# A change to a kernel

A Trainium2 kernel in raw Bass. Each change is traced through the code before it is run; then its result is given, and at the end why.

## The inputs

From the reference program:

~~~python
D_MODEL = 1024
BATCH = 1
SEQ = 1024
DEPTH = 2
DEC_BATCH = 8
DEC_SEQ = 8
PAST_LEN = 2048
PAGE_SIZE = 128
HEAD_DIM = 64
N_HEADS_A = 8
N_KV_A = 2
N_HEADS_B = 8
N_KV_B = 8
N_ATTN_HEADS = N_HEADS_A + N_HEADS_B
WINDOW_A = 128
DILATED_BRANCHES = ((128, 1), (512, 4), (2048, 16))
WINDOW_B = 2048
BLK = 128
POOL_WINDOWS = (2, 4, 8, 16)
N_POOL_GROUPS = 4
POOL_GROUP = D_MODEL // N_POOL_GROUPS
POOL_CTX = 15
D_FF = 4 * D_MODEL
N_ATTN_LAYERS = (DEPTH + 1) // 2
N_POOL_LAYERS = DEPTH // 2
RMS_EPS = 1e-6
NEG = -1e30
Q_A = N_HEADS_A * HEAD_DIM
Q_B = N_HEADS_B * HEAD_DIM
KV_A_W = N_KV_A * HEAD_DIM
KV_B_W = N_KV_B * HEAD_DIM
D_IN = Q_A + Q_B + 2 * KV_A_W + 2 * KV_B_W
D_MIX = Q_A + Q_B
kernel_name = "hybrid_swa_sink_dilated_pool_decoder_step"
_drawn_inputs = setup_inputs
def setup_inputs(seed: int = 0) -> dict:
    key = jax.random.key(seed)
    ks = jax.random.split(key, 16)
    nrm = jax.random.normal
    f32 = jnp.float32
    buf_a = min(WINDOW_A, PAST_LEN)
    buf_b = min(WINDOW_B, PAST_LEN)
    return {
        'x_prompt': nrm(ks[0], (BATCH, SEQ, D_MODEL), f32),
        'x_sample': nrm(ks[1], (DEC_BATCH, DEC_SEQ, D_MODEL), f32),
        'cache_a_k': nrm(ks[2], (N_ATTN_LAYERS, DEC_BATCH, buf_a, N_KV_A, HEAD_DIM), f32),
        'cache_a_v': nrm(ks[3], (N_ATTN_LAYERS, DEC_BATCH, buf_a, N_KV_A, HEAD_DIM), f32),
        'cache_b_k': nrm(ks[4], (N_ATTN_LAYERS, DEC_BATCH, buf_b, N_KV_B, HEAD_DIM), f32),
        'cache_b_v': nrm(ks[5], (N_ATTN_LAYERS, DEC_BATCH, buf_b, N_KV_B, HEAD_DIM), f32),
        'state_pool': nrm(ks[6], (N_POOL_LAYERS, DEC_BATCH, POOL_CTX, D_MODEL), f32),
        'norm_g': 1.0 + 0.05 * nrm(ks[7], (DEPTH, 4, D_MODEL), f32),
        'attn_w_in': nrm(ks[8], (N_ATTN_LAYERS, D_MODEL, D_IN), f32) * D_MODEL ** -0.5,
        'attn_w_out': nrm(ks[9], (N_ATTN_LAYERS, D_MIX, D_MODEL), f32) * D_MIX ** -0.5,
        'attn_sinks': 0.5 * nrm(ks[10], (N_ATTN_LAYERS, N_HEADS_A), f32),
        'pool_w': nrm(ks[11], (N_POOL_LAYERS, N_POOL_GROUPS, POOL_GROUP, POOL_GROUP), f32) * POOL_GROUP ** -0.5,
        'pool_scale': 1.0 + 0.1 * nrm(ks[12], (N_POOL_LAYERS, D_MODEL), f32),
        'mlp_w1': nrm(ks[13], (DEPTH, D_MODEL, D_FF), f32) * D_MODEL ** -0.5,
        'mlp_w2': nrm(ks[14], (DEPTH, D_FF, D_MODEL), f32) * D_FF ** -0.5,
    }
def setup_inputs(seed=0):
    import zlib
    import numpy as np
    out = dict(_drawn_inputs(seed))
    spreads = {}
    factors = {}
    for name, (base, spread) in spreads.items():
        noise = np.random.default_rng([zlib.crc32(name.encode()), seed]).standard_normal(out[name].shape)
        drawn = base * np.exp(spread * noise) if base else spread * noise
        out[name] = __import__('jax').numpy.asarray(drawn.astype(out[name].dtype))
    for name, factor in factors.items():
        out[name] = (out[name] * factor).astype(out[name].dtype)
    return out
~~~

## The kernel

This version passes the check below. Parts that the changes do not touch are left out, as marked.

~~~python
from contextlib import ExitStack
from dataclasses import dataclass, field
import numpy as np
import concourse.bass as bass
from concourse import mybir
F32 = mybir.dt.float32
F32R = mybir.dt.float32r
BF16 = mybir.dt.bfloat16
ALU = mybir.AluOpType
ACT = mybir.ActivationFunctionType
AX = mybir.AxisListType
P = 128
D = 1024
KT = D // P
SEQ = 1024
NB = 8
# ... lines 17 to 19 left out
PT = SEQ // P
NT = PT + 1
TOKEN_CHUNKS = ((0, 384), (384, 384), (768, 320))
HD = 64
NH = 8
# ... lines 25 to 27 left out
FFB = 4
# ... lines 29 to 49 left out
def shape_constants():
# ... lines 51 to 56 left out
    for t in range(CT):
        pair, second = divmod(t, 2)
# ... lines 59 to 101 left out
class Core:
# ... lines 103 to 114 left out
    def at(self, name, offset, shape, dt=F32):
        return self.nc.alloc_sbuf_tensor_at(name, shape, dt, offset=offset)
    def sem(self, name):
        self.stage_sems.append(self.nc.alloc_semaphore(name=name))
# ... lines 119 to 131 left out
def token_rows(prompt, sample, t):
    if t < PT:
        return [(slice(0, P), prompt[t * P:(t + 1) * P, :])]
    return [(slice(0, P - NS), prompt[SEQ - (P - NS):SEQ, :]), (slice(P - NS, P), sample[0:NS, :])]
def stored_rows(prompt, sample, t):
    return token_rows(prompt, sample, t) if t < PT else token_rows(prompt, sample, t)[1:]
def root(core, pool, ms, rstd, shifted, ready, t):
    nc = core.nc
    col = slice(t, t + 1)
# ... lines 141 to 165 left out
class Turned:
    def __init__(self, core, tag, xn, ps, xT_hi, xT_lo):
        self.xn, self.ps, self.xT_hi, self.xT_lo = xn, ps, xT_hi, xT_lo
        self.turned = core.sem(tag + "turned")
        self.hi_done = core.sem(tag + "hi_done")
        self.lo_done = core.sem(tag + "lo_done")
    def wait_slot(self, dve, t):
        if t >= 2:
            dve.wait_ge(self.turned, t - 1)
    def turn(self, core, pe, pre, t):
        pe.wait_ge(pre.normed, t + 1)
        n = len(self.ps)
        if t >= n:
            pe.wait_ge(self.lo_done, t - n + 1)
# ... lines 180 to 182 left out
        last.then_inc(self.turned, 1)
    def take_hi(self, nc, act, t):
        act.wait_ge(self.turned, t + 1)
        c, new = new_columns(t)
        nc.scalar.activation(self.xT_hi[:, :, c], self.ps[t % len(self.ps)][:, :, new], ACT.Copy).then_inc(self.hi_done, 1)
    def take_lo(self, nc, dve, t):
        dve.wait_ge(self.hi_done, t + 1)
        c, new = new_columns(t)
        nc.vector.tensor_tensor(self.xT_lo[:, :, c], self.ps[t % len(self.ps)][:, :, new],
                                self.xT_hi[:, :, c].bitcast(F32), ALU.subtract).then_inc(self.lo_done, 1)
class In:
    XT_HI = (1 + NH // 2) * TOK * 4 + NT * (P + NH * HD) * 4
# ... lines 195 to 200 left out
class Attend:
    KEYS = In.XT_HI
    BIAS_HIGH = KEYS + CT * 2048
    PT = BIAS_HIGH + 3 * 4096
# ... lines 205 to 209 left out
    LEAST = In.K_ROWS
# ... lines 211 to 213 left out
class Sample:
# ... lines 215 to 219 left out
    KT = VA + 1024
# ... lines 221 to 228 left out
    PT = PA + 4 * P * 4
    PT_A = PT + (CT + 1) * P * 4
    SMALL = PT_A + 2 * NS * 4
    O = SMALL + 512
    END = O + 1024
assert Attend.BIAS_LOW + 5 * 4096 == Attend.BIAS_A and Attend.SPREAD + 4096 == In.K_ROWS
assert Sample.END <= 160 * 1024
@dataclass
class InProject:
# ... lines 238 to 242 left out
    lo_done: object
# ... lines 244 to 247 left out
def in_project(core, identity, x_src, gain, w_in, xT_hi, xT_lo, qT, kaT, kbT, v, outs):
    nc = core.nc
    W = 256
# ... lines 251 to 265 left out
    hi_done = core.sem("in_hi_done")
    lo_done = core.sem("in_lo_done")
# ... lines 268 to 280 left out
    FIRST, REST = slice(0, KT // 2), slice(KT // 2, KT)
    def k_store(n, t):
        rows = slice(0, P) if t < PT else slice(P - NS, P)
        if n == 0:
            if t < PT - 1:
                return None
            return (outs["prompt_a_k"] if t < PT else outs["sample_a_k"])[:, :], rows, slice(0, P)
        c = (n - 1) * W
        dst = outs["prompt_b_k"][t * P:(t + 1) * P, c:c + W] if t < PT else outs["sample_b_k"][:, c:c + W]
        return dst, rows, slice(0, W)
    stored_before = {}
    count = [0] * ks
    for i in range(NK * NT):
        stored_before[i] = count[i % ks]
        count[i % ks] += k_store(i // NT, i % NT) is not None
    arrived = [16 * sum(4 if chunks[j] < 2 else 1 for j in range(n % 2, n + 1, 2)) for n in range(len(chunks))]
    def sync(sp):
        def load_x(t):
            if t >= xs:
                sp.wait_ge(pre.normed, t - xs + 1)
            for rows, src in token_rows(*x_src, t):
                sp.dma_start(x[rows, t % xs, :], src).then_inc(x_in[t % xs], 16)
        load_x(0)
        sp.dma_start(pre.gain, gain.partition_broadcast(P)).then_inc(pre.gain_in, 16)
        for n, c in enumerate(chunks):
# ... lines 306 to 311 left out
            if n >= 2:
                sp.wait_ge(lo_done, n - 1)
# ... lines 314 to 320 left out
            for j in range(2):
                for half in range(2):
                    src = half * W + (2 * c + j) * HD
                    dst = (2 * j + half) * HD
                    sp.dma_start(raw[:, n % 2, :, dst:dst + HD],
                                 w_rows[:, :, src:src + HD]).then_inc(raw_in[n % 2], 16)
# ... lines 327 to 330 left out
    def scalar(act, leading_parts):
        def split(n):
# ... lines 333 to 337 left out
            nc.scalar.activation(w_hi[:, n % 2], raw[:, n % 2], ACT.Copy).then_inc(hi_done, 1)
# ... lines 339 to 341 left out
        def store_keys(i):
            if (piece := k_store(*divmod(i, NT))) is not None:
                dst, rows, cols = piece
# ... lines 345 to 352 left out
        nc.scalar.activation(w_hi[:, 0, REST], raw[:, 0, REST], ACT.Copy).then_inc(hi_done, 1)
# ... lines 354 to 388 left out
        for m in range(KT):
            act.wait_ge(q_ready, m + 1)
            for j, (c, w) in enumerate(TOKEN_CHUNKS):
# ... lines 392 to 403 left out
    def vector(dve):
        def lo(n):
            dve.wait_ge(hi_done, n + 1)
            nc.vector.tensor_tensor(w_lo[:, n % 2], raw[:, n % 2], w_hi[:, n % 2].bitcast(F32),
                                    ALU.subtract).then_inc(lo_done, 1)
# ... lines 409 to 415 left out
        nc.vector.tensor_tensor(w_lo[:, 0, FIRST], raw[:, 0, FIRST], w_hi[:, 0, FIRST].bitcast(F32),
                                ALU.subtract).then_inc(lo_first, 1)
        dve.wait_ge(hi_done, 1)
        nc.vector.tensor_tensor(w_lo[:, 0, REST], raw[:, 0, REST], w_hi[:, 0, REST].bitcast(F32),
                                ALU.subtract).then_inc(lo_done, 1)
# ... lines 421 to 424 left out
        def take_keys(i):
            n, t = divmod(i, NT)
# ... lines 427 to 435 left out
        for i in range(NT):
# ... lines 437 to 440 left out
            if i == 4:
                lo(1)
# ... lines 443 to 445 left out
        for n in range(NK):
# ... lines 447 to 449 left out
            lo(n + 2)
        for n in range(NK + 2, len(chunks)):
            lo(n)
    def tensor(pe):
# ... lines 454 to 465 left out
        for n in range(NKV):
            pe.wait_ge(lo_done, n + 1)
            for t in range(NT):
                i = n * NT + t
                if n == 0:
                    pe.wait_ge(tn.lo_done, t + 1)
# ... lines 472 to 474 left out
                for k in range(KT):
                    for a, b in ((xT_hi, w_hi), (xT_hi, w_lo), (xT_lo, w_hi)):
                        last = nc.tensor.matmul(core.ps[:, 6 + i % 2, 0:W], a[:, k, c:c + P], b[:, n % 2, k, :],
                                                start=(k == 0 and b is w_hi and a is xT_hi),
                                                stop=(k == KT - 1 and a is xT_lo))
# ... lines 480 to 484 left out
        for m in range(KT):
            n = NKV + m // 2
            pe.wait_ge(lo_done, n + 1)
# ... lines 488 to 491 left out
            for k in range(KT):
                for a, b in ((w_hi, xT_hi), (w_hi, xT_lo), (w_lo, xT_hi)):
                    lhs = a[:, n % 2, k, (m % 2) * P:(m % 2 + 1) * P]
                    for j, (c, w) in enumerate(TOKEN_CHUNKS):
                        last = nc.tensor.matmul(core.ps[:, 3 * (m % 2) + j, 0:w], lhs, b[:, k, c:c + w],
                                                start=(k == 0 and a is w_hi and b is xT_hi),
                                                stop=(k == KT - 1 and a is w_lo))
            last.then_inc(q_ready, 1)
    return InProject(sync, gpsimd, scalar, vector, tensor, lo_done, kv_taken, NKV * NT, q_ready, q_taken)
class Keys:
# ... lines 502 to 509 left out
    def pair(self, x):
        return self.tiles[:, 2 * x:2 * x + 2, :]
    def load(self, sp, b, x):
        sp.dma_start(self.pair(x).rearrange("p e c -> p (e c)"), cache_pair(self.cache["b_k"], b, x)).then_inc(
# ... lines 514 to 535 left out
def prompt_attention(core, inp, qT, qT_offset, kaT, kbT, v, prompt_bias, sinks, load_sample, q_b, q_a):
    nc = core.nc
    SB = 7
    LAG = 5
    WA, WB = 2 * P, SEQ
    HEADS = 2 * NH
# ... lines 542 to 553 left out
    least = core.at("pa_least", base + Attend.LEAST, [P, PT, HEADS])
    den = core.at("pa_den", base + Attend.LEAST + 512, [P, PT, HEADS])
    rden = core.at("pa_rden", base + Attend.LEAST + 1024, [P, NH * HD])
# ... lines 557 to 560 left out
    hi_done = core.sem("pa_hi_done")
    lo_done = core.sem("pa_lo_done")
    scored = core.sem("pa_scored")
    biased = core.sem("pa_biased")
    exped = core.sem("pa_exped")
    rden_ready = core.sem("pa_rden_ready")
    spread_ready = core.sem("pa_spread_ready")
    turned = core.sem("pa_turned")
    copied = [core.sem("pa_copied_act"), core.sem("pa_copied_dve")]
# ... lines 570 to 588 stand in the diff
    spread_index = [n for n in range(len(groups)) if is_spread(n)]
    def before(n):
        return sum(not is_spread(m) for m in range(n))
    of_pair = {}
    for n, (u, _, _) in enumerate(groups):
        of_pair.setdefault(u, []).append(n)
    def groups_at(step):
        u = step - LAG
        mine = of_pair.get(u - u % 2, [])
        cut = (len(mine) + 1) // 2
        return mine[cut:] if u % 2 else mine[:cut]
    STEPS = U + LAG
    step_of = {n: step for step in range(STEPS) for n in groups_at(step)}
    def batches_at(step):
        return [range(n, min(n + 2, len(groups))) for n in range(0, len(groups), 2)
                if step_of[min(n + 1, len(groups) - 1)] == step]
    def turned_after(u):
        return of_pair[u - u % 2][-1] + 1
    def score_chunks(u):
        w = n_tiles(u) * P
        left = w if w <= 512 else 384 if w <= 768 else 512
        chunks = [(512 - left, 0, left)]
        if w > left:
            chunks.append((512, left, w - left))
        return chunks
    def wide(u):
        return n_tiles(u) * P > 512
    def score_banks(u):
        return core.banks(2 * (u % 2), 2) if wide(u) else core.banks(2 * (u // 2 % 2) + u % 2, 1)
    def score_ps(u):
# ... lines 619 to 656 stand in the diff
        sp.dma_start(bias_a[:].rearrange("p h c -> p (h c)"), prompt_bias[:, 0:NH * WA]).then_inc(tables_in[0], 16)
        table_b = prompt_bias[:, NH * WA:].rearrange("p (h c) -> p h c", h=NH)
        sp.wait_ge(inp.q_ready, KT)
        for x, c in ((1, slice(WB - 2 * P, WB)), (2, slice(0, WB - 2 * P))):
            sp.dma_start(bias_low[:, :, c], table_b[:, 0:5, c]).then_inc(tables_in[x], 16)
# ... lines 662 to 674 stand in the diff
    def high_piece(n):
# ... lines 676 to 683 stand in the diff
                wait_for_scores(act, n)
                high_piece(n)
        def copy(n):
# ... lines 687 to 693 stand in the diff
                return
            m = before(n)
            if m >= 4:
                act.wait_ge(multiplied, m - 3)
# ... lines 698 to 704 stand in the diff
                    copy(n)
            if step < U:
                u = step
                i, j, half = parts_of(u)
                w = n_tiles(u) * P
                act.wait_ge(biased, u + 1)
                d = 2 * j + half
                row = probs[:, u % SB, 0:w + (j < 4)]
                nc.scalar.activation(row, row, ACT.Exp, bias=least[:, i, d:d + 1], scale=-1.0,
                                     accum_out=den[:, i, d:d + 1]).then_inc(exped, 1)
            high_parts(step)
    def vector(dve):
        def take_outputs(u):
# ... lines 718 to 726 stand in the diff
        dve.wait_ge(sink_in, 16)
        nc.vector.tensor_scalar(neg_sink[:], sink_b[:], -1.0, None, ALU.mult).then_inc(sink_ready, 1)
        dve.wait_ge(sink_ready, 1)
        dve.wait_ge(tables_in[0], 16)
        for step in range(STEPS + 1):
            if step < U:
                u = step
                i, j, half = parts_of(u)
# ... lines 735 to 737 left out
                dve.wait_ge(scored, u + 1)
                if u >= SB:
                    dve.wait_ge(turned, turned_after(u - SB))
                if j < 4:
                    table, start = bias_a[:, h, WA - w:], neg_sink[:, h:h + 1]
                    nc.vector.tensor_copy(probs[:, u % SB, w:w + 1], start)
                else:
                    if i in (0, 2) and d == NH:
                        dve.wait_ge(tables_in[1 + i // 2], 32)
# ... lines 747 to 760 stand in the diff
                    m = before(n)
                    if m >= 4:
                        dve.wait_ge(multiplied, m - 3)
# ... lines 764 to 778 stand in the diff
            kv = max(0, j - 3)
            if u == 0:
                pe.wait_ge(inp.q_taken, KT - 1)
            if u == 2:
                pe.wait_ge(inp.q_taken, KT)
                pe.wait_ge(inp.kv_taken, inp.kv_tiles)
            own = slice(i * P, (i + 1) * P)
            for q, k in ((q_hi, k_hi), (q_hi, k_lo), (q_lo, k_hi)):
                for c, kc, w in score_chunks(u):
                    for half in range(2):
                        rows = slice(half * HD, (half + 1) * HD)
                        mm = nc.tensor.matmul(score_banks(u + half)[:, c:c + w],
                                              q[rows, j, own] if q is q_lo else q[rows, j, :],
                                              k[rows, kv, k0 + kc:k0 + kc + w],
                                              start=(q is q_hi and k is k_hi), stop=(q is q_lo))
                        if q is q_lo and kc + w == n_tiles(u) * P:
                            mm.then_inc(scored, 1)
        def turn(n):
            u, g, k = groups[n]
# ... lines 798 to 804 stand in the diff
                last.then_inc(turned, 1)
                return
            if g == 0:
                pe.wait_ge(exped, u + 2)
            for half in range(2):
                for t in range(k):
                    c = (half * k + t) * P
                    last = nc.tensor.transpose(core.ps[:, 4 + n % 2, c:c + P],
                                               probs[:, (u + half) % SB, (g + t) * P:(g + t + 1) * P],
                                               core.identity[:])
            last.then_inc(turned, 1)
        def multiply(n):
            u, g, k = groups[n]
            i, j, _ = parts_of(u)
# ... lines 819 to 825 stand in the diff
                for half in range(2):
                    vc = half * HD if j < 4 else P + (2 * (j - 4) + half) * HD
                    c = (half * k + t) * P
                    last = nc.tensor.matmul(core.ps[half * HD:(half + 1) * HD, 6 + j // 4,
                                                    j % 4 * P:(j % 4 + 1) * P],
                                            v[:, kt, vc:vc + HD], pT[:, before(n) % 4, c:c + P],
                                            start=(g + t == 0), stop=(g + t == n_tiles(u) - 1))
            last.then_inc(multiplied, 1)
        for step in range(STEPS):
            if step < U and step % 2 == 0:
                scores(step)
            for batch in batches_at(step):
# ... lines 838 to 842 left out
        for n in range((len(groups) - 1) // 2 * 2, len(groups)):
# ... lines 844 to 846 left out
class SampleAttention:
# ... lines 848 to 854 left out
    scored: object
    multiplied: object
    o_turned: object
    o_taken: object
def sample_attention(core, qT, kaT, kbT, v, q_b, q_a, cache, sinks, bias_b, bias_a, keys):
# ... lines 860 to 862 left out
    W = CT * P
    OWN = W + P
    RING = (0, 1, 2, 7)
    at = lambda name, offset, shape: core.at("sa_" + name, core.base + offset, shape)
# ... lines 867 to 881 left out
    den = at("den", Sample.SMALL + 192, [P, NB, 5])
    den_sum = at("den_sum", Sample.SMALL + 352, [P, NB, 2])
    rden = at("rden", Sample.SMALL + 416, [P, NB, 2])
# ... lines 885 to 893 left out
    scored = core.sem("sa_scored")
# ... lines 895 to 897 left out
    exped = core.sem("sa_exped")
    den_ready = core.sem("sa_den_ready")
    rden_ready = core.sem("sa_rden_ready")
# ... lines 901 to 904 left out
    o_taken = core.sem("sa_o_taken")
# ... lines 906 to 908 left out
    for b in range(NB + 1):
        if b < NB:
            order += [("key", b, t) for t in range(KG)]
        if b >= 1:
            order += [("prob", b - 1, g) for g in range(len(PG))]
    at = {x: n for n, x in enumerate(order)}
    KEY_COPIERS = (1, 1, 0, 1, 0, 1, 0, 1, 0, 1, 0)
    copier = [KEY_COPIERS[x] if kind == "key" else x % 2 for kind, _, x in order]
    def bank(n):
        return RING[n % len(RING)]
    def copied_by(n):
        return copied[copier[n]], copier[:n + 1].count(copier[n])
    def copy_entry(copy, n):
        kind, b, x = order[n]
        if kind == "key" and x < CT:
            return copy(kT[:, x], core.ps[:, bank(n), :].rearrange("p (c k) -> p c k", c=PAIRS))
        if kind == "key":
            return copy(kT_a[:], core.ps[:, bank(n), 0:P])
        first, count = PG[x]
        if first is None:
# ... lines 929 to 931 left out
    def wait_for_entry(eng, n):
        kind, b, x = order[n]
        if kind == "key":
            eng.wait_ge(keys_turned, KG * b + x + 1)
            if b >= 1:
                eng.wait_ge(scored, b)
        else:
            eng.wait_ge(probs_turned, len(PG) * b + x + 1)
            if b >= 1:
                eng.wait_ge(multiplied, b)
# ... lines 942 to 975 left out
    def scalar(act):
        def copies(kind, b, count):
            for x in range(count):
                n = at[kind, b, x]
                if copier[n] == 0:
                    wait_for_entry(act, n)
                    copy_entry(lambda out, in_: nc.scalar.activation(out, in_, ACT.Copy), n).then_inc(copied[0], 1)
        def exps(b):
            act.wait_ge(negated, b + 1)
            own = slice(W + P - NS + b * NQ, W + P - NS + (b + 1) * NQ)
            own_a = slice(own.start - W + P, own.stop - W + P)
            x = b % 2
            nb, na = neg_m[:, b, 0:1], neg_m[0:HQ, b, 1:2]
            nc.scalar.activation(pb[:, x, 0:W], pb[:, x, 0:W], ACT.Exp, bias=nb, accum_out=den[:, b, 0:1])
            nc.scalar.activation(pb[:, x, own], pb[:, x, own], ACT.Exp, bias=nb, accum_out=den[:, b, 2:3])
            nc.scalar.activation(pa[:, x, 0:P], pa[:, x, 0:P], ACT.Exp, bias=na, accum_out=den[0:HQ, b, 1:2])
            nc.scalar.activation(pa[:, x, own_a], pa[:, x, own_a], ACT.Exp, bias=na, accum_out=den[0:HQ, b, 3:4])
            nc.scalar.activation(den[0:HQ, b, 4:5], sink[:], ACT.Exp, bias=na).then_inc(exped, 1)
        for half in range(2):
            rows = slice(half * HD, (half + 1) * HD)
# ... lines 996 to 999 left out
        for b in range(NB + 1):
            if b >= 1:
                exps(b - 1)
            if b < NB:
                copies("key", b, KG)
            if b >= 1:
                copies("prob", b - 1, len(PG))
    def vector(dve):
        def copies(kind, b, count):
            for x in range(count):
                n = at[kind, b, x]
                if copier[n] == 1:
                    wait_for_entry(dve, n)
                    copy_entry(nc.vector.tensor_copy, n).then_inc(copied[1], 1)
        def softmax(b):
            x = b % 2
            own = slice(W + P - NS + b * NQ, W + P - NS + (b + 1) * NQ)
            own_a = slice(own.start - W + P, own.stop - W + P)
            dve.wait_ge(scored, b + 1)
# ... lines 1019 to 1033 left out
        def normaliser(b):
            dve.wait_ge(exped, b + 1)
            nc.vector.tensor_tensor(den_sum[:, b], den[:, b, 0:2], den[:, b, 2:4], ALU.add).then_inc(den_ready, 1)
            dve.wait_ge(den_ready, 2 * b + 1)
            nc.vector.tensor_tensor(den_sum[0:HQ, b, 1:2], den_sum[0:HQ, b, 1:2], den[0:HQ, b, 4:5],
                                    ALU.add).then_inc(den_ready, 1)
            dve.wait_ge(den_ready, 2 * b + 2)
            nc.vector.reciprocal(rden[:, b], den_sum[:, b]).then_inc(rden_ready, 1)
        def o_copy(b):
            dve.wait_ge(multiplied, b + 1)
            dve.wait_ge(rden_ready, b + 1)
            if b >= 1:
                dve.wait_ge(o_turned, b)
            nc.vector.tensor_scalar(o[:, 0:P], core.ps[:, 3, 0:P], rden[:, b, 0:1], None, ALU.mult)
            nc.vector.tensor_scalar(o[0:HQ, P:2 * P], core.ps[0:HQ, 3, P:2 * P], rden[0:HQ, b, 1:2], None,
                                    ALU.mult).then_inc(o_copied, 1)
        def o_take(b):
            dve.wait_ge(o_turned, b + 1)
            for half in range(2):
                rows = slice(half * HD, (half + 1) * HD)
# ... lines 1054 to 1058 left out
            last.then_inc(o_taken, 1)
        for tile in (m, den, m_cache):
            nc.vector.memset(tile[:], 1.0).then_inc(cleared, 1)
        for half in range(2):
            rows = slice(half * HD, (half + 1) * HD)
# ... lines 1064 to 1067 left out
        for b in range(NB + 1):
            if b < NB:
                copies("key", b, KG)
# ... lines 1071 to 1086 left out
    def tensor(pe):
# ... lines 1088 to 1090 left out
        def turn_keys(b):
            for t in range(KG):
                n = at["key", b, t]
                bank_free(n)
                if t < CT:
                    pe.wait_ge(keys.arrived[t // 2], 16 * (b + 1))
                    for c in range(PAIRS):
                        last = nc.tensor.transpose(core.ps[:, bank(n), c * P:(c + 1) * P],
                                                   keys.pair(t // 2)[:, t % 2, c * P:(c + 1) * P],
# ... lines 1100 to 1104 left out
        def score(b):
            for n in (at["key", b, KG - 1], at["key", b, KG - 2]):
# ... lines 1107 to 1112 left out
            own = slice(SEQ + b * NQ, SEQ + (b + 1) * NQ)
# ... lines 1114 to 1123 left out
            nc.tensor.matmul(score_a[:, P:P + NQ], q_a[:, b, :], kaT[:, own], start=True,
                             stop=True).then_inc(scored, 1)
        def turn_probs(b):
            pe.wait_ge(exped, b + 1)
            for g, (first, count) in enumerate(PG):
                n = at["prob", b, g]
                bank_free(n)
                for x in range(count):
                    if first is None:
# ... lines 1133 to 1139 left out
        def multiply(b):
            pe.wait_ge(v_in[b % 2], 16 * (CT // 2 + 1) * (b // 2 + 1))
            if b >= 1:
                pe.wait_ge(o_taken, b)
# ... lines 1144 to 1169 left out
    return SampleAttention(sync, gpsimd, scalar, vector, tensor, NB * KG, keys_turned, scored, multiplied, o_turned, o_taken)
DOWN_TILES = [PT] + list(range(PT))
PLACES = [0, PT] + list(range(1, PT))
class Norm:
# ... lines 1174 to 1181 left out
    def square(self, nc, act, x, q, rows=slice(0, P), junk=None):
        if q >= 1:
            act.wait_ge(self.squared, q)
        nc.scalar.activation((self.junk if junk is None else junk)[rows], x, ACT.Square, scale=1.0 / 32,
# ... lines 1186 to 1189 left out
    def scale(self, nc, dve, x, out, q, rows=slice(0, P)):
# ... lines 1191 to 1195 left out
class Residual:
# ... lines 1197 to 1201 left out
    def load(self, sp, src, q):
        for rows, piece in token_rows(*src, PLACES[q]):
            sp.dma_start(self.x(q)[rows, :], piece).then_inc(self.x_in[q % len(self.slots)], 16)
    def wait_loaded(self, eng, q):
        n = len(self.slots)
        pieces = sum(1 + (PLACES[u] == PT) for u in range(q % n, q + 1, n))
        eng.wait_ge(self.x_in[q % n], 16 * pieces)
class Mlp:
    PARTS = 2 * NT
    def __init__(self, core, tag, w1, w2, sb, xT_hi, xT_lo):
# ... lines 1212 to 1216 left out
        self.hi_done = core.sem(tag + "hi_done")
        self.lo_done = core.sem(tag + "lo_done")
# ... lines 1219 to 1238 left out
    def load(self, sp, b, n, ahead=0, first=False):
        if n in (3, 4, 5, 6):
            src = self.w2[bass.ds((b + ahead) * (FFB * P) + (n - 3) * P, P), :]
        else:
            src = self.w1_rows[:, :, bass.ds((b + ahead) * (FFB * P) + (3 if n == 7 else n) * P, P)]
        if not first:
            sp.wait_ge(self.lo_done, b * 8 + (8 * ahead + n - 1))
        sp.dma_start(self.raw_view(n), src).then_inc(self.raw_in[n % 2], 16)
# ... lines 1247 to 1253 left out
    def split_hi(self, act, b, n, ahead=0, first=False):
# ... lines 1255 to 1261 left out
        self.nc.scalar.activation(self.split_into(n)[0], self.raw_view(n), ACT.Copy).then_inc(self.hi_done, 1)
    def hidden_hi(self, act, b, i, first=False):
# ... lines 1264 to 1267 left out
        for j, (c, w) in enumerate(TOKEN_CHUNKS):
# ... lines 1269 to 1293 left out
    def split_lo(self, dve, b, n, ahead=0):
        dve.wait_ge(self.hi_done, b * 8 + (8 * ahead + n + 1))
        hi, lo = self.split_into(n)
        self.nc.vector.tensor_tensor(lo, self.raw_view(n), hi.bitcast(F32), ALU.subtract).then_inc(self.lo_done, 1)
    def hidden_lo(self, dve, b, i):
        nc, sb = self.nc, self.sb
        for j, (c, w) in enumerate(TOKEN_CHUNKS):
# ... lines 1301 to 1307 left out
            op = nc.vector.tensor_tensor(sb.h_lo[:, i, c:c + prompt], sb.square[:, n % 2, 0:prompt],
                                         sb.h_hi[:, i, c:c + prompt].bitcast(F32), ALU.subtract)
            if prompt < w:
                op = nc.vector.tensor_tensor(sb.h_hi[:, i, TOK:TOK + NS], sb.square[:, n % 2, prompt:w],
                                             sb.h_hi[:, i, SEQ:TOK].bitcast(F32), ALU.subtract)
# ... lines 1313 to 1331 left out
    def wait_tile_added(self, eng, tile):
        eng.wait_ge(self.part_added, (NBLK - 1) * self.PARTS + 2 * (DOWN_TILES.index(tile) + 1))
# ... lines 1334 to 1337 left out
    def wait_whole(self, eng, q):
        if PLACES[q] == PT:
            eng.wait_ge(self.sample_taken, 1)
        else:
            self.wait_tile_added(eng, PLACES[q])
# ... lines 1343 to 1348 left out
    def up(self, pe, b, i, ahead=0, first=False):
        pe.wait_ge(self.lo_done, b * 8 + (8 * ahead + (8 if i == 3 else i + 1)))
# ... lines 1351 to 1377 left out
    def down(self, pe, b, first=False):
        pe.wait_ge(self.lo_done, b * 8 + 7)
# ... lines 1380 to 1384 left out
    def last_down(self, pe, between):
        b = NBLK - 1
        pe.wait_ge(self.lo_done, b * 8 + 7)
# ... lines 1388 to 1433 left out
def trunk(core, sample, qT, qT_offset, xT_hi, xT_lo, ins, gains, tables, x_in, x1, x3, outs):
# ... lines 1435 to 1459 left out
    before = core.at("t_before", XT_HI + 8 * KB, [NB * CTX, D])
# ... lines 1461 to 1529 left out
    turned = core.sem("m1_turned")
# ... lines 1531 to 1549 left out
        return sum(len(out_columns(u)) for u in range(q))
# ... lines 1551 to 1572 left out
    with nc.Block() as block:
        @block.sync
        def _(sp):
            def load_w_out(i):
                for part, src in w_out_pieces(i):
                    sp.dma_start(wo_raw[part, wo_slot(i), :], src).then_inc(wo_in[i], 16)
            def load_x(j):
# ... lines 1580 to 1582 left out
                for r, piece in stored_rows(*x_in, OUT_TILES[j]):
                    sp.dma_start(out_x(j)[r, :], piece).then_inc(out_x_in[j % 2], 16)
            def store_x1(j):
                sp.wait_ge(x1_added, j + 1)
                for r, piece in stored_rows(*x1, OUT_TILES[j]):
                    sp.dma_start(piece, out_x(j)[r, :]).then_inc(x1_stored[j % 2], 16)
# ... lines 1589 to 1610 left out
            sp.wait_ge(m0.lo_done, NBLK * 8)
# ... lines 1612 to 1644 left out
            for q in range(NT):
                sp.wait_ge(x3_added, q + 1)
                for r, piece in stored_rows(*x3, PLACES[q]):
                    sp.dma_start(piece, y[r, PLACES[q], :]).then_inc(x3_stored, 16)
# ... lines 1649 to 1653 left out
            sp.wait_ge(m1.lo_done, NBLK * 8)
# ... lines 1655 to 1658 left out
            for q in range(NT):
                for x, c in enumerate(out_columns(q)):
                    sp.wait_ge(out_added, out_pieces(q) + x + 1)
                    for r, piece in stored_rows(outs["y_prompt"], outs["y_sample"], PLACES[q]):
                        sp.dma_start(piece[:, c], y[r, PLACES[q], c]).then_inc(out_stored, 16)
# ... lines 1664 to 1668 left out
        def _(pool):
# ... lines 1670 to 1704 left out
        def _(act):
# ... lines 1706 to 1723 left out
            def take_hi(q):
                act.wait_ge(turned, q + 1)
                c, new = new_columns(PLACES[q])
                nc.scalar.activation(xT_hi[:, :, c], turned_ps(q)[:, :, new], ACT.Copy).then_inc(xT_hi_done, 1)
            def split_o(j):
                if o_slot(j) is None:
                    act.wait_ge(sample.o_taken, NB)
# ... lines 1731 to 1735 left out
            def split_w_out(i):
                act.wait_ge(wo_in[i], 16 * len(w_out_pieces(i)))
                if i == 0:
                    act.wait_ge(sample.scored, NB)
# ... lines 1740 to 1837 left out
            act.wait_ge(turned, NT)
# ... lines 1839 to 1843 left out
        def _(dve):
# ... lines 1845 to 1907 left out
            def next_input(q):
                r = rows_of(q)
                if q >= 3:
                    dve.wait_ge(turned, q - 2)
                pre1.scale(nc, dve, y[r, PLACES[q], :], xn[r, q % 3, :], q, r)
            def take_lo(q):
                dve.wait_ge(xT_hi_done, q + 1)
                c, new = new_columns(PLACES[q])
                nc.vector.tensor_tensor(xT_lo[:, :, c], turned_ps(q)[:, :, new], xT_hi[:, :, c].bitcast(F32),
                                        ALU.subtract).then_inc(xT_lo_done, 1)
# ... lines 1918 to 1943 left out
            def split_w_out(i):
                dve.wait_ge(wo_hi_done, i + 1)
                nc.vector.tensor_tensor(wo_lo[:, wo_slot(i), :], wo_raw[:, wo_slot(i), :], wo_hi[:, i, :].bitcast(F32),
                                        ALU.subtract).then_inc(wo_lo_done, 1)
# ... lines 1948 to 1960 left out
            def take_out_lo(j):
                dve.wait_ge(out_hi_done, j + 1)
                c, new = new_columns(OUT_TILES[j])
                nc.vector.tensor_tensor(xT_lo[:, :, c], turn_ps[:, :, new], xT_hi[:, :, c].bitcast(F32),
                                        ALU.subtract).then_inc(out_lo_done, 1)
# ... lines 1966 to 2069 left out
        def _(pe):
# ... lines 2071 to 2110 left out
            def turn(q):
# ... lines 2112 to 2119 left out
                op.then_inc(turned, 1)
# ... lines 2121 to 2125 left out
            def multiply(j, i):
# ... lines 2127 to 2129 left out
                else:
                    hi, lo = o_hi[:, o_slot(j), k, :], o_lo[:, k, o_columns(j)]
# ... lines 2132 to 2172 left out
            pe.wait_ge(m0.lo_done, 1)
# ... lines 2174 to 2198 left out
            pe.wait_ge(m1.lo_done, 1)
# ... lines 2200 to 2213 left out
def build(nc, ins, tables, outs, scratch):
# ... lines 2215 to 2218 left out
    with ExitStack() as ctx:
        core = Core(nc, ctx)
        with ExitStack() as attention:
# ... lines 2222 to 2239 left out
            with nc.Block() as block:
                @block.sync
                def _(sp):
# ... lines 2243 to 2245 left out
                def _(pool):
# ... lines 2247 to 2249 left out
                def _(act):
# ... lines 2251 to 2253 left out
                def _(dve):
# ... lines 2255 to 2257 left out
                def _(pe):
# ... lines 2259 to 2294 left out
    for name, (shape, _) in results.items():
# ... lines 2296 to 2301 left out
~~~

## The check

Each version is built for the chip and then run in the instruction-level simulator with its race detector on. The run must end, and the outputs must be finite and agree with the reference within bounds. A version can fail by a data race, a semaphore race, a deadlock, NaN or inf, wrong values, a read of memory that it has not written, or a refusal by the build. The simulator fills memory that was never written with NaN and refuses most reads of bytes that still belong to an earlier tile.

## Change 1, to the kernel above

~~~diff
--- before.py
+++ after.py
@@ -570,19 +570,29 @@
     multiplied = core.sem("pa_multiplied")
     o_taken = core.sem("pa_o_taken")
     U = PT * HEADS
+    sequence = [(0, j) for j in range(4)]
+    windows = [(i, j) for i in range(1, PT) for j in range(4)]
+    for i in range(PT):
+        for j in range(4, KT):
+            sequence.append((i, j))
+            for _ in range(2):
+                if windows:
+                    sequence.append(windows.pop(0))
+    place = {pair: p for p, pair in enumerate(sequence)}
+    closing = [2 * p + 1 for p, (_, j) in enumerate(sequence) if j % 4 == 3]
     def parts_of(u):
-        return u // HEADS, u % HEADS // 2, u % 2
+        return *sequence[u // 2], u % 2
     def head(j, half):
         return j + 4 * half if j < 4 else 2 * (j - 4) + half
     def first_tile(u):
         i, j, _ = parts_of(u)
         return 0 if j >= 4 else max(0, i - 1)
     def n_tiles(u):
-        return u // HEADS + 1 - first_tile(u)
+        return parts_of(u)[0] + 1 - first_tile(u)
     groups = []
     for u in range(0, U, 2):
         groups += [(u, g, min(2, n_tiles(u) - g)) for g in range(0, n_tiles(u), 2)]
-        if u % NH == NH - 2:
+        if u + 1 in closing:
             groups.append((u, 0, 0))
     def is_spread(n):
         return groups[n][2] == 0
@@ -619,38 +629,46 @@
         c, _, _ = score_chunks(u)[0]
         return score_banks(u)[:, c:c + n_tiles(u) * P]
     def biased_before(u):
-        if wide(u):
-            return u
-        return u - 1 if u >= 2 and wide(u - 2) else u - 2
-    copier = [int(n % 2 == 1 and u % HEADS >= NH and k > 0) for n, (u, _, k) in enumerate(groups)]
+        return u if wide(u) else u - 2
+    copier = [int(n % 2 == 1 and k > 0) for n, (u, _, k) in enumerate(groups)]
+    rounds = {u: x for x, u in enumerate(closing)}
+    def group_of(n):
+        return rounds[groups[n][0] + 1]
     def wait_for_copy(n):
         if is_spread(n):
-            nc.tensor.wait_ge(spread_ready, groups[n][0] // NH + 1)
+            nc.tensor.wait_ge(spread_ready, group_of(n) + 1)
         else:
             mine = [copier[m] for m in range(n + 1) if not is_spread(m)]
             nc.tensor.wait_ge(copied[copier[n]], mine.count(copier[n]))
+    pieces = []
+    for i in range(PT):
+        first_used = min(place[i, 0], place[i, 4])
+        pieces.append((max(-1, first_used - 5), i, None))
+        for j in range(0, KT, 2):
+            free = place[i - 1, j + 1] + 1 if i > 0 else -1
+            pieces.append((max(free, place[i, j] - 4), i, j))
+    pieces.sort(key=lambda piece: piece[0])
+    piece_no = {(i, j): n for n, (_, i, j) in enumerate(pieces)}
+    assert all(p < (place[i, j] if j is not None else place[i, 0]) for p, i, j in pieces)
+    LEADING = 3
+    assert [j for _, _, j in pieces[:LEADING]] == [None, 0, 2]
     def split_pieces(step):
-        i, at = step // HEADS, step % HEADS
-        if step < 0:
-            return [0, 1, 2]
-        if at == NH + 1 and i + 1 < PT:
-            return [3 * (i + 1), 3 * (i + 1) + 1]
-        return [3 * i + 2] if at == 1 and 0 < i < PT else []
+        return [n for n, (p, _, _) in enumerate(pieces) if n >= LEADING and max(p, 0) * 2 + 1 == step]
     def piece_views(n):
-        i, kind = divmod(n, 3)
+        _, i, j = pieces[n]
         c = slice(i * P, (i + 1) * P)
-        if kind == 0:
+        if j is None:
             return [(kaT[:, c], k_hi[:, 0, c], k_lo[:, 0, c]), (kbT[:, :, c], k_hi[:, 1:, c], k_lo[:, 1:, c])]
-        pairs = slice(4 * (kind - 1), 4 * kind)
+        pairs = slice(j, j + 2)
         return [(qT[:, pairs, c], q_hi[:, pairs, :], q_lo[:, pairs, c])]
     def table_of(h):
         return bias_low[:, h, :] if h < 5 else bias_high[:, h - 5, :]
     def lo_pieces(n):
-        return sum(1 + (m % 3 == 0) for m in range(n))
+        return sum(1 + (j is None) for _, _, j in pieces[:n])
     def wait_for_scores(eng, n):
-        i, kind = divmod(n, 3)
-        if kind > 0 and i > 0:
-            eng.wait_ge(scored, HEADS * (i - 1) + NH * kind)
+        _, i, j = pieces[n]
+        if j is not None and i > 0:
+            eng.wait_ge(scored, 2 * place[i - 1, j + 1] + 2)
     def sync(sp):
         sp.dma_start(sink_b[:], sinks.partition_broadcast(P)).then_inc(sink_in, 16)
         sp.wait_ge(inp.lo_done, 8)
@@ -662,13 +680,12 @@
             sp.dma_start(bias_high[:, :, c], table_b[:, 5:NH, c]).then_inc(tables_in[x], 16)
         load_sample(sp)
     def gpsimd(pool):
-        for step in range(-1, U):
-            for n in split_pieces(step):
-                pool.wait_ge(hi_done, lo_pieces(n + 1))
-                for x, (src, hi, lo) in enumerate(piece_views(n)):
-                    if lo_pieces(n) + x > 0:
-                        pool.wait_ge(lo_done, lo_pieces(n) + x)
-                    nc.gpsimd.tensor_tensor(lo, src, hi.bitcast(F32), ALU.subtract).then_inc(lo_done, 1)
+        for n in range(len(pieces)):
+            pool.wait_ge(hi_done, lo_pieces(n + 1))
+            for x, (src, hi, lo) in enumerate(piece_views(n)):
+                if lo_pieces(n) + x > 0:
+                    pool.wait_ge(lo_done, lo_pieces(n) + x)
+                nc.gpsimd.tensor_tensor(lo, src, hi.bitcast(F32), ALU.subtract).then_inc(lo_done, 1)
         pool.wait_ge(turned, len(groups))
         nc.gpsimd.memset(q_b[:], 0.0)
         nc.gpsimd.memset(q_a[:], 0.0)
@@ -676,8 +693,8 @@
         for x, hi, lo in piece_views(n):
             nc.scalar.activation(hi, x, ACT.Copy).then_inc(hi_done, 1)
     def leading_parts():
-        high_piece(0)
-        high_piece(1)
+        for n in range(LEADING):
+            high_piece(n)
     def scalar(act):
         def high_parts(step):
             for n in split_pieces(step):
@@ -687,7 +704,7 @@
             u, _, k = groups[n]
             act.wait_ge(turned, n + 1)
             if is_spread(n):
-                x = u // NH
+                x = group_of(n)
                 if x >= 2:
                     act.wait_ge(o_taken, x - 1)
                 nc.scalar.activation(spread[:, x % 2, :], core.ps[:, 4 + n % 2, :], ACT.Copy).then_inc(spread_ready, 1)
@@ -698,7 +715,6 @@
             nc.scalar.activation(pT[:, m % 4, 0:2 * k * P], core.ps[:, 4 + n % 2, 0:2 * k * P],
                                  ACT.Copy).then_inc(copied[0], 1)
         act.wait_ge(inp.q_taken, KT)
-        high_piece(2)
         for step in range(STEPS):
             for n in (n for batch in batches_at(step) for n in batch):
                 if copier[n] == 0:
@@ -718,9 +734,9 @@
             i, j, _ = parts_of(u)
             group = j // 4
             dve.wait_ge(multiplied, before(turned_after(u)))
-            x = u // NH
+            x = rounds[u]
             dve.wait_ge(spread_ready, x + 1)
-            dve.wait_ge(lo_done, lo_pieces(3 * i + 2 + group))
+            dve.wait_ge(lo_done, lo_pieces(piece_no[i, j - 1] + 1))
             nc.vector.tensor_tensor(qT[:, 4 * group:4 * group + 4, i * P:(i + 1) * P],
                                     core.ps[:, 6 + group, :].rearrange("p (j c) -> p j c", j=4),
                                     spread[:, x % 2, :].rearrange("p (j c) -> p j c", j=4), ALU.mult).then_inc(o_taken, 1)
@@ -747,14 +763,6 @@
                     table, start = table_of(h)[:, WB - w:], -NEG
                 nc.vector.tensor_tensor_reduce(probs[:, u % SB, 0:w], score_ps(u), table, -0.125, start,
                                                ALU.add, ALU.min, least[:, i, d:d + 1]).then_inc(biased, 1)
-            if 1 <= step <= U and step % NH == 0:
-                i, d = divmod(step - NH, HEADS)
-                dve.wait_ge(exped, step)
-                if step > NH:
-                    dve.wait_ge(turned, spread_index[step // NH - 2] + 1)
-                nc.vector.reciprocal(rden[:].rearrange("p (h d) -> p h d", h=NH),
-                                     den[:, i, d:d + NH].rearrange("p (h o) -> p h o", o=1).to_broadcast([P, NH, HD])
-                                     ).then_inc(rden_ready, 1)
             for n in (n for batch in batches_at(step) for n in batch):
                 if copier[n] == 1:
                     dve.wait_ge(turned, n + 1)
@@ -764,15 +772,25 @@
                     k = groups[n][2]
                     nc.vector.tensor_copy(pT[:, m % 4, 0:2 * k * P],
                                           core.ps[:, 4 + n % 2, 0:2 * k * P]).then_inc(copied[1], 1)
+            if step - 2 in closing:
+                x = rounds[step - 2]
+                i, j, _ = parts_of(step - 2)
+                d = 2 * j + 2 - NH
+                dve.wait_ge(exped, step - 1)
+                if x >= 1:
+                    dve.wait_ge(turned, spread_index[x - 1] + 1)
+                nc.vector.reciprocal(rden[:].rearrange("p (h d) -> p h d", h=NH),
+                                     den[:, i, d:d + NH].rearrange("p (h o) -> p h o", o=1).to_broadcast([P, NH, HD])
+                                     ).then_inc(rden_ready, 1)
             u = step - LAG - 3
-            if u >= 0 and u % NH == NH - 1:
+            if u in closing:
                 take_outputs(u)
         take_outputs(U - 1)
     def tensor(pe):
         def scores(u):
             i, j, _ = parts_of(u)
-            if u % NH == 0:
-                pe.wait_ge(lo_done, lo_pieces(3 * i + 2 + u // NH % 2))
+            if j % 2 == 0:
+                pe.wait_ge(lo_done, lo_pieces(max(piece_no[i, None], piece_no[i, j]) + 1))
             if biased_before(u) > 0:
                 pe.wait_ge(biased, biased_before(u))
             k0 = first_tile(u) * P
@@ -798,7 +816,7 @@
             if n >= 2:
                 wait_for_copy(n - 2)
             if is_spread(n):
-                pe.wait_ge(rden_ready, u // NH + 1)
+                pe.wait_ge(rden_ready, group_of(n) + 1)
                 for p in range(4):
                     last = nc.tensor.transpose(core.ps[:, 4 + n % 2, p * P:(p + 1) * P], rden[:, p * P:(p + 1) * P],
                                                core.identity[:])
@@ -819,7 +837,7 @@
             if is_spread(n):
                 return
             if g == 0 and j % 4 == 0 and i > 0:
-                pe.wait_ge(o_taken, 2 * i - 1 + j // 4)
+                pe.wait_ge(o_taken, rounds[2 * place[i - 1, j + 3] + 1] + 1)
             wait_for_copy(n)
             for t in range(k):
                 kt = first_tile(u) + g + t
~~~

### Trace

1. The hunks, in order.
   - `sequence`, `place` and `closing` reorder the 64 pairs. `parts_of`, `n_tiles` and the spread positions follow.
   - `biased_before` drops a clause. `copier` gives DVE odd groups of every kind with k > 0.
   - `pieces` re-cuts the q/k splits, with the waits in `wait_for_scores`, gpsimd and `leading_parts`.
   - `take_outputs` uses `rounds` and `piece_no`. The reciprocal moves after the DVE copies and to two steps after the closing unit.
   - PE waits in `scores`, `turn` and `multiply` are rewritten (`lo_done`, `rden_ready`, `o_taken`).

2. Sequence by hand.
   - Places 0-3 are (0,0..3), then 4:(0,4), 5:(1,0), 6:(1,1), 7:(0,5), 8:(1,2), 9:(1,3), 10:(0,6), 11:(2,0), 12:(2,1), 13:(0,7), 14:(2,2), 15:(2,3), 16:(1,4).
   - The 28 later windows run out after 14 dense pairs: 43:(3,5), 44:(7,2), 45:(7,3), 46:(3,6), 47:(3,7).
   - Then come 48-51:(4,4..7), 52-55:(5,4..7), 56-59 and 60-63.
   - Closing units are 7, 19, 27, 31, 43, 51, 55, 67, 75, 79, 91, 95, 103, 111, 119, 127, sixteen rounds.

3. Does `biased_before` lose protection in the score banks? A narrow u uses bank 2*(u//2%2)+u%2. The last user of that bank is u-4 or u-3 of a narrow pair, which `biased >= u-2` covers for both halves. Wide units (n_tiles > 4) need i >= 4 and j >= 4, so places 48-63, all after the last window. Narrow never follows wide, and wide waits for u. Closed.

4. Can ACT overwrite `q_hi[:, pairs]` while it is read? Piece (i,j) with i > 0 waits `scored >= 2*place[i-1,j+1]+2`, so both pairs' scores of row block i-1 are complete. PE had waited `lo_done` for that piece before those scores, so the Pool read of the old `q_hi` is finished too. For (1,0): place[0,1]=1, wait 4; units 0-3 are those of places 0 and 1. Closed.

5. Are K pieces early enough? `scores` waits at even j for the later of the K piece and the q piece, in `pieces` order, and earlier i have earlier K pieces. The assert bounds each q piece before its pair. For row block 1, K appears at max(-1, 5-5)=0, before place 5. Closed. The leading three are (0,None), (0,0), (0,2), matching the second assert.

6. Spread and rden. Closings can be 4 units apart: 27 and 31. The reciprocal for 31 is at DVE step 33 and waits for the turn of 27's spread group. That group belongs to pair u=26, second part, step 27+5=32, or one step later if batched with its successor. DVE step 33 has already done its biases and copies, so PE reaches that turn. `spread[:, x % 2]` waits `o_taken >= x-1`. No fault in this pair.

7. Output banks. Windows accumulate in bank 6 and dense pairs in bank 7. The first `multiply` of a row block waits `o_taken` for the round closed by (i-1, j+3). For windows the gap from closing to next use is 2 places, for example 3→5. After place 47 the dense gap is 1 place: (3,7)→(4,4), (4,7)→(5,4). The question is whether DVE can reach `take_outputs` before PE needs it, because it sits at `step = u + 8`, after that step's copies.

8. Group indices before place 48. Windows give 32 groups, one each. Dense pairs of i=0..3 give 4*(1+1+2+2)=24. Spreads give 12. So (4,4), g=0, is n=68.
   - Unit 96 has groups 68, 69 at step 101 and 70 at step 102. Group 71 (u=98) is at 103, so batch {70,71} is at 103.
   - `take_outputs(95)` is at DVE step 103, after copy(71).
   - Copy(71) needs `multiplied >= before(71)-3`, which is before(68): group 68 is not required. It also needs turn(71).
   - The lines giving turn/multiply order inside a batch are left out. With the batch's turns first, this one passes.

9. Next row block. Places 48-51 have 3 groups each plus one spread: 12+1=13, so (5,4), g=0, is n=81, an odd index. Here u=104 and n_tiles=6, so the groups are 81, 82, 83. `groups_at(109)` gives 81 and 82, `groups_at(110)` gives 83. Unit 106 has groups 84, 85, 86, with 84 and 85 at step 111. Batches by even n: {80,81} at 109, {82,83} at 110, {84,85} at 111.

10. What does multiply(81) wait for? i=5, j=4, g=0, so `pe.wait_ge(o_taken, rounds[2 * place[4, 7] + 1] + 1)`. place[4,7]=51, closing unit 103, `rounds[103]`=12, so `o_taken >= 13`. The thirteenth increment is `take_outputs(103)`, issued by DVE at `step - LAG - 3 == 103`, so step 111.

11. What must DVE do before that at step 111? The copy loop comes before it in the body: `for n in (n for batch in batches_at(step) ...)`. For n=85, `copier[85]` is 1 (odd, k=2 > 0). With m = before(85), `dve.wait_ge(multiplied, m - 3)`. Groups 81, 82, 83, 84 are all non-spread (the spread of pair 102 is n=80), so before(85)=before(81)+4 and m-3 = before(81)+1. That count includes the increment of multiply(81) itself.

12. The cycle. DVE copy(85) waits for multiply(81) on `multiplied`. Multiply(81) on PE waits for `o_taken >= 13`. That increment is issued on DVE only after copy(85) in program order. Since ScalarE/VectorE queues are strict FIFO by the Trainium skill's PSUM page, DVE cannot pass it. The hidden intra-batch order does not matter: the `multiplied` wait alone closes the ring. No other instruction increments `o_taken` between rounds.

13. Was this impossible before? The old order put four window pairs between (i-1,7) and (i,4), so the output of a bank had about ten steps before reuse. The new tail removes that gap, consistent with step 7.

14. Other tails. Row blocks 6 and 7 have the same one-place gap but are never reached. The final `take_outputs(U - 1)` comes after the loop.

15. Weighing. Splits, score banks, rden and spread show no earlier fault. The ring at groups 81 and 85 is fixed by static counts, so it occurs on every schedule: DVE, PE, and then the engines waiting on them should stop for ever in prompt attention around step 111. The forecast is a deadlock.

Verdict before the run: it deadlocks (chance of passing: 4 in 100).

### Result

The version deadlocked.

~~~text
DeadlockException: Deadlock detected!
simulate(): machine quiescent with 5 timeline(s) still parked — deadlock:
  Core 0: DVE waits for PE, PE waits for DVE.
  The program has branches, so an instruction said to be still to come may never run.
  Core 0: DVE is stuck at I-1876 (EventSemaphore, just before kernel.py:773): pa_turned (Sem149) is 84 and must be >= 86. PE I-5176 (Matmult, kernel.py:830) would add 1, but comes 9 instructions after I-5166, where PE is stuck; 43 more instructions would add to it.
  Core 0: PE is stuck at I-5166 (EventSemaphore, just before kernel.py:847): pa_o_taken (Sem153) is 12 and must be >= 13. DVE I-1881 (TensorTensor, kernel.py:740) would add 1, but comes 3 instructions after I-1876, where DVE is stuck; 3 more instructions would add to it.
  Core 0: PL is stuck at I-306 (EventSemaphore, just before kernel.py:688): pa_hi_done (Sem142) is 45 and must be >= 46. ACT I-1061 (Activation, kernel.py:694) would add 1, but comes 7 instructions after I-1049, where ACT is stuck; 2 more instructions would add to it.
  Core 0: ACT is stuck at I-1049 (EventSemaphore, just before kernel.py:715): pa_turned (Sem149) is 84 and must be >= 85. PE I-5176 (Matmult, kernel.py:830) would add 1, but comes 9 instructions after I-5166, where PE is stuck; 43 more instructions would add to it.
  ... the rest is left out
~~~

## Trying a fix

Steps 10 to 12 found this ring. PE's `pa_o_taken` 12, needing 13, is multiply(81). DVE's `pa_turned` 84, needing 86, is copy(85), stopped one wait before step 12's `multiplied`. `take_outputs(103)` must precede the step's other DVE waits.

~~~diff
--- before.py
+++ after.py
@@ -746,4 +746,6 @@
         dve.wait_ge(tables_in[0], 16)
         for step in range(STEPS + 1):
+            if step - LAG - 3 in closing:
+                take_outputs(step - LAG - 3)
             if step < U:
                 u = step
@@ -783,7 +785,4 @@
                                      den[:, i, d:d + NH].rearrange("p (h o) -> p h o", o=1).to_broadcast([P, NH, HD])
                                      ).then_inc(rden_ready, 1)
-            u = step - LAG - 3
-            if u in closing:
-                take_outputs(u)
         take_outputs(U - 1)
     def tensor(pe):
~~~

At step 111 `take_outputs(103)` now precedes copy(85). Moving it only before the copies would leave a later ring: at step 127 the bias of unit 127 waits for `turned` 115, behind multiply(111), which likely precedes turn(114) and waits for `take_outputs(119)`. The new place precedes that bias too. The risk is taking outputs before PE can finish them, but their multiplies need only copies from earlier DVE steps. A fault later in the kernel could still show. Chance of passing: 86 in 100.

The patched version passed the check.

The run confirms that the ring at step 111 is gone; it was not run on a chip. The bias ring at step 127 was never run alone and rests on a guessed turn order. "must precede the step's other DVE waits" overstates it for step 111, where only the copy waits stood in the way; the bias waits had passed. The patch cures the ring, but every in-loop take now precedes its step's bias, also at steps where no ring asked for it. "their multiplies need only copies from earlier DVE steps" leaves out that the first multiply of a row block with i > 0 also waits for an earlier take, which also comes at an earlier DVE step.

## Why change 1 failed

The deciding rule is static program order: an increment placed on DVE after a wait cannot release that wait, since DVE's queue is strict FIFO by the Trainium skill's PSUM page. The same waits would hang a chip (not run). Before the change, four window pairs stood between (i-1,7) and (i,4), so the late take came at least six steps before the turn of the first group whose multiply reuses bank 7.

The trace in hindsight. Steps 9 to 12 decided it. Step 11 took the `multiplied` wait as DVE's blocker, but the message shows DVE parked on the `turned` wait in the same copy; that one closes the ring first, and the `multiplied` wait would close it too. Step 8 rested on left-out lines, "With the batch's turns first"; the count of 12 shows `take_outputs(95)` was passed, and 84 turns at the stall fit turning a batch before multiplying the previous one. Step 14 left row blocks 6 and 7 uncounted. Row block 6 holds the same ring at step 119: copy(99) waits for `multiplied` at before(94)+2, which includes multiply(94), and multiply(94) waits for `take_outputs(111)`, which stands behind that copy. With that turn order, row block 7 holds one that closes before its copies, through the bias of unit 127. The failing run reached neither; the patched version moves both takes as well, and ran to the end.

To carry over. When a reordering shortens the distance between a bank's last use and its reuse, recount where the freeing instruction stands in its engine's program order, against every wait placed before it, those of copies and of other work alike, at the shortest gap and for each group-index parity.
